# A change to a kernel

A Trainium2 kernel in raw Bass. Each change is traced through the code before it is run; then its result is given, and at the end why.

## The inputs

From the reference program:

~~~python
D_MODEL = 1024
BATCH = 1
SEQ = 1024
DEPTH = 2
CHUNK = 64
BRANCH_WIDTH = D_MODEL // 2
N_BRANCHES = 4
HEAD_DIM = 64
N_Q_HEADS = BRANCH_WIDTH // HEAD_DIM
N_KV_HEADS = 2
Q_PER_KV = N_Q_HEADS // N_KV_HEADS
KV_WIDTH = N_KV_HEADS * HEAD_DIM
WINDOW = 128
WINDOW_CHUNKS = WINDOW // CHUNK
ROPE_THETA = 10000.0
POOL_WINDOWS = (2, 4, 8, 16)
N_POOL_GROUPS = len(POOL_WINDOWS)
POOL_GROUP = BRANCH_WIDTH // N_POOL_GROUPS
SGU_CHUNK = 128
N_SGU_GROUPS = 4
SGU_GROUP = BRANCH_WIDTH // N_SGU_GROUPS
CONV_WIDTH = 31
EPS = 1e-6
_SIZES = (
    BRANCH_WIDTH, KV_WIDTH, KV_WIDTH, BRANCH_WIDTH,
    BRANCH_WIDTH, BRANCH_WIDTH,
    BRANCH_WIDTH, BRANCH_WIDTH, BRANCH_WIDTH,
    BRANCH_WIDTH, BRANCH_WIDTH, BRANCH_WIDTH,
    N_BRANCHES * D_MODEL,
)
IN_WIDTH = int(sum(_SIZES))
SPLIT_POINTS = tuple(int(v) for v in np.cumsum(_SIZES)[:-1])
kernel_name = "hybrid_parallel_gated_streaming_block"
_drawn_inputs = setup_inputs
def setup_inputs(seed: int = 0) -> dict:
    key = jax.random.key(seed)
    ks = jax.random.split(key, 20)
    f32 = jnp.float32
    nrm = lambda k, shape, s: jax.random.normal(k, shape, f32) * s
    L, W = DEPTH, BRANCH_WIDTH
    return {
        "x": nrm(ks[0], (BATCH, SEQ, D_MODEL), 1.0),
        "norm_g": 1.0 + nrm(ks[1], (L, D_MODEL), 0.05),
        "w_in": nrm(ks[2], (L, D_MODEL, IN_WIDTH), D_MODEL ** -0.5),
        "q_norm_g": 1.0 + nrm(ks[3], (L, HEAD_DIM), 0.05),
        "k_norm_g": 1.0 + nrm(ks[4], (L, HEAD_DIM), 0.05),
        "attn_sinks": nrm(ks[5], (L, N_Q_HEADS), 0.5),
        "pool_mix": nrm(ks[6], (L, N_POOL_GROUPS, POOL_GROUP, POOL_GROUP), POOL_GROUP ** -0.5),
        "pool_scale": 1.0 + nrm(ks[7], (L, W), 0.1),
        "sgu_ln_g": 1.0 + nrm(ks[8], (L, W), 0.05),
        "sgu_ln_b": nrm(ks[9], (L, W), 0.02),
        "sgu_w": nrm(ks[10], (L, N_SGU_GROUPS, SGU_CHUNK, SGU_CHUNK), SGU_CHUNK ** -0.5),
        "sgu_b": 1.0 + nrm(ks[11], (L, N_SGU_GROUPS, SGU_CHUNK), 0.1),
        "conv_w": nrm(ks[12], (L, CONV_WIDTH, W), CONV_WIDTH ** -0.5),
        "conv_b": nrm(ks[13], (L, W), 0.02),
        "conv_ln_g": 1.0 + nrm(ks[14], (L, W), 0.05),
        "conv_ln_b": nrm(ks[15], (L, W), 0.02),
        "w_branch": nrm(ks[16], (L, N_BRANCHES, W, D_MODEL), W ** -0.5),
        "w_out": nrm(ks[17], (L, D_MODEL, D_MODEL), D_MODEL ** -0.5),
    }
def setup_inputs(seed=0):
    import zlib
    import numpy as np
    out = dict(_drawn_inputs(seed))
    spreads = {}
    factors = {'q_norm_g': 8.0,
     'k_norm_g': 8.0,
     'attn_sinks': 8.0,
     'sgu_ln_g': 3.358,
     'sgu_ln_b': 7.84,
     'conv_b': 5.627,
     'conv_ln_g': 3.896,
     'conv_ln_b': 8.0}
    for name, (base, spread) in spreads.items():
        noise = np.random.default_rng([zlib.crc32(name.encode()), seed]).standard_normal(out[name].shape)
        drawn = base * np.exp(spread * noise) if base else spread * noise
        out[name] = __import__('jax').numpy.asarray(drawn.astype(out[name].dtype))
    for name, factor in factors.items():
        out[name] = (out[name] * factor).astype(out[name].dtype)
    return out
~~~

## The kernel

This version passes the check below. Parts that the changes do not touch are left out, as marked.

~~~python
from contextlib import ExitStack
import concourse.bass as bass
from concourse import mybir
from concourse.alu_op_type import AluOpType as ALU
F32 = mybir.dt.float32
F32R = mybir.dt.float32r
ACT = mybir.ActivationFunctionType
AX = mybir.AxisListType
P = 128
LAYERS = 2
D = 1024
SEQ = 1024
W = 512
HD = 64
CHUNK = 64
# ... lines 16 to 19 left out
HALF = 512
# ... lines 21 to 23 left out
POOL_W = (2, 4, 8, 16)
POOL_PAD = 16
PW = POOL_PAD + SEQ
EPS = 1e-6
SCALE = HD ** -0.5
NEG = -1e30
UK = 4
# ... lines 31 to 37 stand in the diff
C_CLG = C_CB + WT
C_CLB = C_CLG + WT
C_PS = C_CLB + WT
C_SG = C_PS + WT
C_SB = C_SG + WT
C_SINK = C_SB + WT
# ... lines 44 to 51 left out
STAGES = (("Q", 2), ("U", 2), ("ZC", 2), ("MC", 4), ("GLU", 4), ("ZA", 2), ("MA", 4), ("P", 2), ("ZB", 2), ("MB", 4),
          ("ZD", 2), ("MD", 4), ("O", 4))
MERGES = ("MC", "MA", "MB", "MD")
GATES = ("ZC", "ZA", "ZB", "ZD")
PROD = ("p1", "p6", "p5", "p7", "p2", "p3", "p4")
BLOCKS = ("B11", "B12", "B22", "B21")
BANK_OF = {"p1": "a", "p6": "b", "p5": "c", "p7": "d", "p2": "a", "p3": "c", "p4": "d",
           "B11": "b", "B12": "a", "B22": "c", "B21": "d"}
TAKEN_BEFORE = {"p1": 0, "p6": 0, "p5": 0, "p7": 0, "p2": 1, "p3": 1, "p4": 1,
                "B11": 1, "B12": 2, "B22": 2, "B21": 2}
TAKES = {"U": (2, 2, 2, 2), "GLU": (2, 1, 3, 3), "P": (2, 1, 2, 2), "Q": (2, 1, 2, 2), "O": (2, 2, 2, 2)}
TAKES.update({st: (3, 2, 3, 3) for st in MERGES}, **{st: (2, 2, 3, 3) for st in GATES})
SQUASHED = {"U": 0, "Q": 0, "P": 0, "GLU": 1, "O": 0}
SQUASHED.update({st: 3 for st in MERGES}, **{st: 4 for st in GATES})
FIRST_OUT = ("w11", "w21", "w12", "w22")
FIRST_BANK = {(0, 0): "b", (0, 1): "a", (1, 0): "d", (1, 1): "c"}
def blocks(st, i):
    return ("B11", "B21", "B12", "B22") if (st, i) == ("MD", 3) else BLOCKS
def schedule():
    unit, form, step, last, freed, bank, squashed, sums = {}, {}, {}, {}, {}, {}, {}, {}
# ... lines 72 to 79 left out
    for name, n in STAGES:
        merge = name in MERGES
        for i in range(n):
            bank[name, i], squashed[name, i], sums[name, i] = dict(count), n_sq, n_sum
            for q in ("w11", "w21", "w22", "w12") + (("bA", "bB") if merge else ()):
                unit[name, i, q] = len(unit)
            if (name, i) == ("O", 0):
# ... lines 87 to 94 left out
            for q in PROD + (("bA", "bB") if merge else ()):
                form[name, i, q] = len(form)
            for q in PROD + (blocks(name, i) if merge else ()):
                step[name, i, q] = len(step)
            for q in PROD:
                last[form[name, i, q]] = step[name, i, q]
            freed[unit[name, i, "w11"]] = form[name, i, "p5"]
            freed[unit[name, i, "w21"]] = form[name, i, "p7"]
            freed[unit[name, i, "w12"]] = form[name, i, "p2"]
            freed[unit[name, i, "w22"]] = form[name, i, "p4"]
# ... lines 105 to 113 left out
    return unit, form, step, last, freed, bank, count, squashed, n_sq, sums, n_sum
UNIT, FORM, STEP, LAST, FREED, BANK, BANK_N, SQ, SQ_N, SUM, SUM_N = schedule()
UNITS, FORMS, STEPS = len(UNIT), len(FORM), len(STEP)
CONV_GLU, CONV_ZA, CONV_MA, CONV_P, CONV_ZB = 10, 6, 16, 6, 2
def hybrid_block(nc, x, wstream, cols, rows, sgu_wt, pool_mix, rope, ident_in, edge_in, x_rows, out):
    ctx = ExitStack()
    with ctx:
        cursor = [(nc.sbuf_base + 31) // 32 * 32]
        def place(name, shape, dt, at=None):
# ... lines 123 to 130 left out
        def sem(name):
            return ctx.enter_context(nc.semaphore(name))
        fhi = [place(f"fhi{s}", [P, UK, HALF], F32R) for s in range(7)]
        flo = [place(f"flo{s}", [P, UK, HALF], F32R) for s in range(7)]
# ... lines 135 to 137 left out
        OPERAND = {"p1": S_B11, "p6": S_F6, "p5": S_F5, "p2": S_B21, "p7": S_F7, "p3": S_B22, "p4": S_F4}
# ... lines 139 to 211 left out
        st = place("st", [P, 8, 8], F32)
# ... lines 213 to 215 left out
        allp = place("allp", [P, LAYERS, C_N], F32)
# ... lines 217 to 223 left out
        acc = ctx.enter_context(nc.psum_tensor("acc", [P, 2, SEQ], F32))
        aux = ctx.enter_context(nc.psum_tensor("aux", [P, 2, SEQ], F32))
        BANK_AP = dict(a=acc[:, 0, 0:HALF], b=acc[:, 0, HALF:SEQ], c=acc[:, 1, 0:HALF], d=acc[:, 1, HALF:SEQ])
        qd = nc.dram_tensor("qd", (P, WT, SEQ), F32).ap()
        rd = nc.dram_tensor("rd", (LAYERS, TT, P), F32).ap()
# ... lines 229 to 244 left out
        q_loaded = [sem(f"q_loaded{i}") for i in range(2)]
        o_stored = [sem(f"o_stored{i}") for i in range(2)]
        o_loaded = sem("o_loaded")
        m_stored = [sem(f"m_stored{i}") for i in range(4)]
        m_added = [sem(f"m_added{i}") for i in range(4)]
        m_loaded = [sem(f"m_loaded{i}") for i in range(4)]
# ... lines 251 to 256 stand in the diff
        lo_made = sem("lo_made")
        step_done = sem("step_done")
        taken = {k: sem(f"taken_{k}") for k in "abcd"}
        squashed = sem("squashed")
        xsq_ready = sem("xsq_ready")
        xsq_added = sem("xsq_added")
# ... lines 263 to 331 left out
        X_DONE = [(0, 0), (0, 1), (1, 0), (1, 1)]
        for i in range(1, 4):
            X_DONE += [(2 * i + 1, 1), (2 * i, 0), (2 * i, 1), (2 * i + 1, 0)]
# ... lines 335 to 340 left out
        def begins_sum(n):
            return X_DONE[n] in ((0, 0), (0, 1))
# ... lines 343 to 346 left out
        FORM_SRC = {"B11": (x11, S_B11), "B22": (x22, S_B22), "B21": (x21, S_B21), "F5": (x11, S_F5),
# ... lines 348 to 363 left out
        def stepped(L, *key):
            return L * STEPS + STEP[key] + 1
        def split(L, *key):
            return L * FORMS + FORM[key] + 1
        def bank_n(L, bank, key, k=0):
            return L * BANK_N[bank] + BANK[key][bank] + k
# ... lines 370 to 384 left out
        def x_block(k, t):
            return XQ[k // UK, t][:, k % UK, :]
# ... lines 387 to 415 left out
        def _(sp):
            def load_unit(L, *key):
                u = L * UNITS + UNIT[key]
                if u >= RAWS:
                    before = u - RAWS
                    sp.wait_ge(lo_made, before // UNITS * FORMS + FREED[before % UNITS] + 1)
                sp.dma_start(raw[:, u % RAWS, :], wstream[u]).then_inc(raw_loaded[u % RAWS], 16)
# ... lines 423 to 426 left out
            def store_blocks(L, st, i):
                for n, q in enumerate(BLOCKS):
                    bank = BANK_OF[q]
                    sp.wait_ge(taken[bank], bank_n(L, bank, (st, i), {"B11": 2, "B12": 3, "B22": 3, "B21": 3}[q]))
                    r, t = PLACE[q]
                    sp.dma_start(md[2 * i + r, t], prev[:, n, :]).then_inc(m_stored[n], 16)
            def store_q(L, i):
                sp.wait_ge(roped, 3 * L + 2 + i)
# ... lines 435 to 439 left out
            def load_q(L, m):
                for p in range(2):
                    sp.wait_ge(q_stored[p], 16 * 8 * (L + 1))
                if m >= 2:
                    sp.wait_ge(scored, L * TT + m - 1)
# ... lines 445 to 447 left out
            def store_o(L, m):
                sp.wait_ge(o_ready, L * TT + m + 1)
                sp.dma_start(od[m], ost[:, m % 2, :, :].rearrange("p j c -> p (j c)")).then_inc(o_stored[m % 2], 16)
            def load_x(k):
                for t in (1, 0):
                    sp.dma_start(x_block(k, t), x[k * P:(k + 1) * P, t * HALF:(t + 1) * HALF]
                                 ).then_inc(x_first if (k, t) == (0, 1) else x_loaded[k], 16)
                    if (k, t) == (0, 1):
                        load_unit(0, "VS", 0)
                        sp.dma_start(allp[:], cols).then_inc(cols_loaded, 16)
                if k:
                    load_unit(0, "VS", k)
            def load_row(t):
                if t >= 4:
                    sp.wait_ge(rows_squared, t - 3)
# ... lines 463 to 468 left out
            load_rows(sp, 0)
            sp.wait_ge(norms_stored, 16)
            sp.dma_start(spreads[:], rd[0:1].rearrange("o t p -> o (t p)").partition_broadcast(P)
                         ).then_inc(spread_loaded, 16)
            for L in range(LAYERS):
# ... lines 474 to 478 left out
                if L == 0:
                    sp.dma_start(ident[:], ident_in).then_inc(ident_loaded, 16)
# ... lines 481 to 498 left out
                for i in range(4):
# ... lines 500 to 508 left out
                    if i == 3:
                        sp.wait_ge(step_done, stepped(L, "MC", 3, "B21"))
                        for p in range(2):
                            sp.wait_ge(o_stored[p], 16 * 4 * (L + 1))
                        for m in range(TT):
                            sp.dma_start(oc[:, :, m * P:(m + 1) * P], od[m].rearrange("p (j c) -> p j c", j=WT)
# ... lines 515 to 520 left out
                sp.wait_ge(pv_done, L * TT + TT)
                sp.dma_start(edge[:], edge_in).then_inc(edge_loaded, 16)
                for i in range(2):
                    if i == 0:
                        sp.wait_ge(taken["d"], bank_n(L, "d", ("MA", 2), 3))
                    else:
                        sp.wait_ge(taken["b"], bank_n(L, "b", ("MA", 3), 2))
                    sp.dma_start(pmix[i][:], pool_mix[L, 1 - i]).then_inc(mix_loaded[i], 16)
# ... lines 529 to 535 left out
                for i in range(4):
                    if i == 1:
                        sp.wait_ge(gated, first_gated(L, "ZD"))
                        for bank in "bcd":
                            sp.wait_ge(taken[bank], bank_n(L, bank, ("MD", 0)))
                        for n in range(4):
                            sp.wait_ge(m_added[n], 16 * adds_before(L, "MD"))
                        for d in range(6):
                            for t in range(2):
                                sp.dma_start(merged_block(d, t), md[d, t]).then_inc(mx_loaded[d], 16)
                        for n, q in enumerate(BLOCKS):
                            r, t = PLACE[q]
                            sp.dma_start(prev[:, n, :], md[6 + r, t]).then_inc(m_loaded[n], 16)
                    load_pair(L, "MD", i)
                load_pair(L, "O", 0)
                load_pair(L, "O", 1)
                sp.wait_ge(step_done, stepped(L, "MD", 3, "B22"))
                src = x if L == 0 else out
                if L:
                    for p in range(2):
                        sp.wait_ge(x_stored[p], 16 * KT * L)
                for i in range(4):
                    if i > 1:
                        load_pair(L, "O", i)
                    for k in ((0, 1), (2, 3), (4, 5), (6, 7))[i]:
# ... lines 561 to 566 stand in the diff
                u = L * UNITS + UNIT[key]
                if key[0] == "P":
                    pool.wait_ge(folded, folded_n(L, *key[1:]))
                else:
                    pool.wait_ge(raw_loaded[u % RAWS], 16 * (u // RAWS + 1))
                return raw[:, u % RAWS, :]
# ... lines 573 to 581 left out
            def add_block(L, st, i, q):
                n = BLOCKS.index(q)
                bank = BANK_OF[q]
                pool.wait_ge(taken[bank], bank_n(L, bank, (st, i), {"B11": 2, "B12": 3, "B22": 3, "B21": 3}[q]))
                if (st, i) == ("MA", 0):
                    pool.wait_ge(m_stored[n], 16 * 4 * (L + 1))
                elif i == 0:
# ... lines 589 to 595 left out
            for L in range(LAYERS):
# ... lines 597 to 601 left out
                for st, n in STAGES:
                    for i in range(n):
                        if (st, i) == ("O", 0):
# ... lines 605 to 623 left out
                        low(L, w21, st, i, "p7")
# ... lines 625 to 631 left out
                        low(L, w22, st, i, "p4")
# ... lines 633 to 637 left out
        def _(pe):
            def three(dst, hi, lo, slot, kt0, first, last, cols=slice(0, HALF), resumed=False, half=None):
                for k in range(UK):
                    if half and k == UK // 2:
                        half()
                    wh = whi[:, slot, k * P:(k + 1) * P]
                    wl = wlo[:, slot, k * P:(k + 1) * P]
                    for n, (w, m) in enumerate(((wh, hi), (wh, lo), (wl, hi))):
                        mm = nc.tensor.matmul(dst, w, m[:, kt0 + k, cols], start=first and k == 0 and n == 0,
                                              stop=last and k == UK - 1 and n == 2, skip_group_check=resumed)
                return mm
            def pair(L, st, i, between=None):
                between = between or {}
                for q in PROD + (blocks(st, i) if st in MERGES else ()):
                    if q in between:
                        between[q]()
                    bank = BANK_OF[q]
                    name = {"B11": "bA", "B12": "bA", "B22": "bB", "B21": "bB"}.get(q, q)
                    slot = (L * FORMS + FORM[st, i, name]) % SLOTS
                    half = None
                    if (st, i) == ("Q", 0):
                        if q == "p1":
                            pe.wait_ge(form_ready, form_n(L, RESTS, "B22", 1))
                        pe.wait_ge(form_ready, form_n(L, RESTS, NEEDS[q], 0))
                        def half(q=q):
                            pe.wait_ge(form_ready, form_n(L, RESTS, NEEDS[q], 1))
                        pe.wait_ge(vs_taken, 8 * L + (6 if bank in "ab" else 8))
                    if (st, i) == ("O", 1) and q in ("p6", "p5", "p7", "p4"):
# ... lines 666 to 672 stand in the diff
                    else:
                        t = PLACE[q][1]
                        if q == "B11":
                            pe.wait_ge(gated, first_gated(L, "Z" + st[1]))
                        mm = three(BANK_AP[bank], bhi, blo, slot, 0, True, True, slice(t * HALF, (t + 1) * HALF))
                    mm.then_inc(step_done, 1)
            def token_major(L):
                for k in range(KT):
# ... lines 681 to 685 left out
                    for n_tile, (kx, tile) in enumerate(work):
# ... lines 687 to 694 left out
                        slot = (L * FORMS + FORM["VS", kx]) % SLOTS
                        s = X_SLOT[kx // UK, tile // 4]
                        at = slice(tile % 4 * P, (tile % 4 + 1) * P)
                        for m, (h, w) in enumerate(((fhi, whi), (flo, whi), (fhi, wlo))):
                            mm = nc.tensor.matmul(tile_bank(tile), h[s][:, kx % UK, at], w[:, slot, :],
                                                  start=kx == 0 and m == 0, stop=kx == KT - 1 and m == 2)
                        if k == KT - 1 and n_tile == 3:
                            mm.then_inc(half_done, 1)
                        if tile == 3:
                            mm.then_inc(step_done, 1)
            def keys_values(L):
                for k in range(4):
                    pe.wait_ge(lo_made, split(L, "KV", k))
                    slot = (L * FORMS + FORM["KV", k]) % SLOTS
                    for tile in range(TT):
                        if k == 0 and tile % 4 == 0:
                            pe.wait_ge(vs_taken, 8 * L + 2 + tile // 2)
                        for e in range(2):
                            kx = 2 * k + e
                            s = X_SLOT[kx // UK, tile // 4]
                            at = slice(tile % 4 * P, (tile % 4 + 1) * P)
                            w_at = slice(e * 2 * P, (e + 1) * 2 * P)
                            for m, (h, w) in enumerate(((fhi, whi), (flo, whi), (fhi, wlo))):
                                mm = nc.tensor.matmul(kv_bank(tile), h[s][:, kx % UK, at], w[:, slot, w_at],
                                                      start=kx == 0 and m == 0 and tile % 2 == 0,
                                                      stop=kx == KT - 1 and m == 2, skip_group_check=True)
                    mm.then_inc(step_done, 1)
            def token_sums(L):
                pe.wait_ge(taken["d"], L * BANK_N["d"])
                pe.wait_ge(xsq_added, 2 * (KT - 1))
                for n in range(TT):
                    mm = nc.tensor.matmul(acc[:, 1, HALF + n:HALF + n + 1], sumsq[:, n * P:(n + 1) * P],
                                          ones[:, 0:1], start=True, stop=True)
                mm.then_inc(tok_summed, 1)
# ... lines 729 to 734 left out
            def turn_k(L):
                pe.wait_ge(ident_loaded, 16)
                pe.wait_ge(kv_taken, 16 * (L + 1))
                for t in range(TT):
                    mm = nc.tensor.transpose(aux[:, 0, t * P:(t + 1) * P], krow[:, t, :], ident[:])
                mm.then_inc(turned, 1)
            def sgu_mix(L, groups):
# ... lines 742 to 748 left out
                for g in groups:
                    for n in range(TT):
                        mm = nc.tensor.matmul(aux[:, g % 2, n * P:(n + 1) * P], vs[g // 2][:, g % 2, n, :],
                                              sgt[:, g, :], start=True, stop=True)
                    mm.then_inc(sgu_mixed, 1)
            def head_sums(L, n):
# ... lines 755 to 760 left out
                for t in range(2):
                    at = slice(t * HALF, (t + 1) * HALF)
                    nc.tensor.matmul(aux[:, n % 2, at], block_ones[:], sqh[n][:, at], start=True, stop=False)
                    mm = nc.tensor.matmul(aux[:, n % 2, at], block_ones[:], tmp_r[n][:, at], start=False, stop=True)
                mm.then_inc(qk_summed, 1)
            def scores(L, m):
# ... lines 767 to 773 left out
                for e in range(2):
                    for jp in range(2):
                        n = 2 * e + jp
                        for g in range(2):
                            rows_g = slice(g * HD, (g + 1) * HD)
                            keys = ks[rows_g, :] if e == 0 else kt[rows_g, m * P:(m + 1) * P]
                            mm = nc.tensor.matmul(aux[:, 0, g * HALF + n * P:g * HALF + (n + 1) * P],
                                                  qs[rows_g, m % 2, e, 2 * jp:2 * jp + 2, :],
                                                  keys, start=True, stop=True)
                mm.then_inc(scored, 1)
            def turn_probs(L, m):
# ... lines 785 to 787 left out
                for n in range(8):
                    mm = nc.tensor.transpose(aux[:, 1, n * P:(n + 1) * P], prob[:, n, :], ident[:])
                mm.then_inc(p_turned, 1)
            def weigh_values(L, m):
                pe.wait_ge(pt_ready, L * TT + m + 1)
                for e in range(2):
                    for g in range(2):
                        n = 4 * g + 2 * e
                        v = vst[:, m % 2, g * HD:(g + 1) * HD] if e == 0 else vt[:, m, g * HD:(g + 1) * HD]
                        mm = nc.tensor.matmul(aux[g * HD:(g + 1) * HD, 1, e * 4 * CHUNK:(e + 1) * 4 * CHUNK], v,
                                              probt[:, n:n + 2, :], start=True, stop=True)
                mm.then_inc(pv_done, 1)
            def fold(L, i, names):
                pe.wait_ge(mix_loaded[i], 16 * (L + 1))
                for q in names:
# ... lines 803 to 808 left out
                    for k in range(UK):
                        mm = nc.tensor.matmul(aux[:, 0, at + k * P:at + (k + 1) * P],
                                              raw[:, u % RAWS, k * P:(k + 1) * P],
                                              pmix[i][:, int(q in ("w21", "w22")), :], start=True, stop=True)
                    mm.then_inc(fold_done, 1)
            def conv_ones(done):
                for t in range(2):
                    at = slice(t * HALF, (t + 1) * HALF)
                    nc.tensor.matmul(aux[:, 0, at], ones_r[:], csum_hi[:, at], start=True, stop=False)
                    mm = nc.tensor.matmul(aux[:, 0, at], ones_r[:], csum_lo[:, at], start=False, stop=True)
                mm.then_inc(done, 1)
# ... lines 820 to 827 left out
            def first_out(L):
                for q in FIRST_OUT:
                    half, tile = {"w11": (0, 0), "w21": (0, 1), "w12": (1, 0), "w22": (1, 1)}[q]
                    pe.wait_ge(lo_made, split(L, "O", 0, q))
                    slot = (L * FORMS + FORM["O", 0, q]) % SLOTS
                    for t in range(2):
# ... lines 834 to 836 left out
                        bank = FIRST_BANK[tile, t]
                        if half == 0:
                            pe.wait_ge(taken[bank], bank_n(L, bank, ("O", 0)))
                        s = MIX_SLOT[operand[t]]
                        three(BANK_AP[bank], fhi[s], flo[s], slot, 0, half == 0, half == 1).then_inc(step_done, 1)
# ... lines 842 to 889 left out
        def _(act):
            def copy(dst, src):
                return nc.scalar.activation(dst, src, ACT.Copy)
            def high(f):
# ... lines 894 to 897 left out
                if f >= SLOTS:
                    old = f - SLOTS
                    act.wait_ge(step_done, old // FORMS * STEPS + LAST[old % FORMS] + 1)
                name = key[-1]
                if name in ("p6", "p5", "p7", "p3"):
                    act.wait_ge(sums_made, sum_n(L, key[0], key[1], {"p5": 1, "p6": 2, "p7": 3, "p3": 4}[name]))
# ... lines 904 to 965 left out
            def form_rounded(L, *parts):
                for q, n in parts:
                    src, slot = FORM_SRC[q]
                    if q in ("F5", "F6"):
                        act.wait_ge(step_done, stepped(L, "KV", 1))
                    elif q in ("F7", "B21"):
                        act.wait_ge(step_done, stepped(L, "KV", 2 + n))
                    else:
                        act.wait_ge(step_done, stepped(L, "VS", 3))
# ... lines 975 to 979 left out
                    copy(fhi[slot][:, at, :], src[:, at, :]).then_inc(form_hi, 1)
            def begin_pair(L, st, i, after=None):
                act.wait_ge(step_done, stepped(L, st, i, "p1"))
# ... lines 983 to 987 left out
            def squash(L, st, i, q, func):
                bank, k, buf = {"C22": ("d", 1, y1[:]), "C12": ("c", 2, v1[:]), "C21": ("d", 2, xs_of(st, i))}[q]
                if st not in MERGES:
                    buf = BANK_AP[{"C22": "b", "C12": "c", "C21": "d"}[q]]
                act.wait_ge(taken[bank], bank_n(L, bank, (st, i), k))
                nc.scalar.activation(buf, buf, func).then_inc(squashed, 1)
            def squash_first(L, st, i, func):
                act.wait_ge(step_done, stepped(L, st, i, "p2"))
                if st == "GLU" and i:
                    act.wait_ge(taken["d"], bank_n(L, "d", (st, i)))
# ... lines 998 to 1001 left out
            def branch_rounded(L, st, i, q, src):
                r, t = {"C11": (0, 0), "C22": (1, 1), "C12": (0, 1), "C21": (1, 0)}[q]
                if q == "C11":
                    act.wait_ge(taken["a"], bank_n(L, "a", (st, i), 2))
# ... lines 1006 to 1081 left out
            def take_kv(L, c):
                act.wait_ge(rms_turned, 16 * (L + 1))
                act.wait_ge(step_done, stepped(L, "KV", 3))
# ... lines 1085 to 1090 left out
            def square_a(L, n):
                if n:
                    st, i = QK_AT[n]
                    act.wait_ge(taken["a"], bank_n(L, "a", (st, i), 2))
                    act.wait_ge(taken["c"], bank_n(L, "c", (st, i), 2))
# ... lines 1096 to 1102 left out
            def square_b(L, n):
                st, i = QK_AT[n]
                act.wait_ge(taken["d"], bank_n(L, "d", (st, i), 2))
# ... lines 1106 to 1144 left out
            def mix_rounded(L, q, ds):
                if q == "F4":
                    act.wait_ge(step_done, stepped(L, "O", 0, "w21", 1))
                else:
                    act.wait_ge(step_done, stepped(L, "MD", 3, SLOT_LEFT[q]))
                for e in ds:
                    if q[0] == "F":
                        act.wait_ge(mix_formed, L * len(MIX_FORMS) + MIX_FORMS.index((q, e)) + 1)
                    else:
                        d, t = mix_src(q, e)
                        b = {(0, 0): "B11", (0, 1): "B12", (1, 1): "B22", (1, 0): "B21"}[d % 2, t]
                        bank = BANK_OF[b]
                        act.wait_ge(taken[bank], bank_n(L, bank, ("MD", d // 2), 2 if b == "B11" else 3))
                    copy(fhi[MIX_SLOT[q]][:, e, :], mix_part(q, e)).then_inc(mix_hi, 1)
# ... lines 1159 to 1179 left out
            for L in range(LAYERS):
# ... lines 1181 to 1201 left out
                act.wait_ge(step_done, stepped(L, "VS", 7))
# ... lines 1203 to 1218 left out
                def plain_pair(st, i, first=None, after=None):
                    begin_pair(L, st, i, after)
                    for q in ("p7", "p2", "p3", "p4"):
                        if q == "p2" and first:
                            act.wait_ge(step_done, stepped(L, st, i, "p2"))
# ... lines 1224 to 1235 left out
                plain_pair("Q", 1, first_of(qlo[1]), {
                    "p1": lambda: (square_a(L, 1), square_b(L, 1)),
                    "p6": lambda: (sgu_scales(), inverse_root(L, 0)),
                    "p7": lambda: (square_high(L, 1), swap_k(L)),
                    "p3": lambda: load_rope(L), "p4": lambda: normal_vsb(L)})
# ... lines 1241 to 1248 left out
                for i in range(4):
                    begin_pair(L, "GLU", i)
                    next_high(L, "GLU", i, "p7")
# ... lines 1252 to 1255 left out
                    next_high(L, "GLU", i, "p4")
# ... lines 1257 to 1262 left out
                for i in range(2):
                    def first(i=i):
                        copy(pt[tile_of("P", i, 0)][:, POOL_PAD:POOL_PAD + HALF], BANK_AP["a"]).then_inc(taken["a"], 1)
                    plain_pair("P", i, first, None if i else {
                        "p5": lambda L=L: take_folded(L, 1, ("w11", "w21")),
                        "p7": lambda L=L: take_folded(L, 1, ("w22", "w12"))})
# ... lines 1269 to 1305 left out
                merge_pair(L, "MD", 3, {"p1": lambda: mixes(("B11", range(4))),
                                        "p7": lambda: mixes(("F5", range(4))),
                                        "p2": lambda: mixes(("B21", (0, 1))),
                                        "p3": lambda: mixes(("B22", (0, 1))),
                                        "C21": lambda: mixes(("B12", range(4))),
                                        "bA": lambda: mixes(("B21", (2, 3)), ("B22", (2,)))})
# ... lines 1312 to 1317 stand in the diff
                def square_x(*ns):
                    if L + 1 < LAYERS:
                        for n in ns:
                            if n == 0:
                                act.wait_ge(mix_ready, mix_n(L, "F7", 3))
                            x_squared(n, x_block(*X_DONE[n]))
# ... lines 1324 to 1327 left out
                next_high(L, "O", 0, "w11")
                mixes(("F7", range(4)), ("F6", range(4)))
                next_high(L, "O", 0, "w21")
                store_x(0)
                next_high(L, "O", 0, "w12")
                store_x(1)
                store_x(2)
                next_high(L, "O", 0, "w22")
                store_x(3)
                def next_rounded(i, q, ks):
                    if L + 1 < LAYERS and i == 3:
                        act.wait_ge(step_done, stepped(L, "O", 3, q))
# ... lines 1340 to 1342 left out
                for i in range(1, 4):
                    begin_pair(L, "O", i, {"p1": lambda: square_x(0, 1), "p6": lambda: mixes(("F4", range(4))),
                                           "p5": lambda: square_x(2, 3)} if i == 1 else
                               {"p5": lambda i=i: next_rounded(i, "p5", (0, 1, 2, 3))})
                    next_high(L, "O", i, "p7")
                    new_x(4 * i)
                    next_high(L, "O", i, "p2")
                    new_x(4 * i + 1)
                    next_rounded(i, "p2", (4,))
                    next_high(L, "O", i, "p3")
                    new_x(4 * i + 2)
                    next_rounded(i, "p2", (5,))
                    next_high(L, "O", i, "p4")
                    new_x(4 * i + 3)
# ... lines 1357 to 1362 stand in the diff
                return nc.vector.tensor_tensor(out, a, b, ALU.mult)
            def add(out, a, b):
                return nc.vector.tensor_tensor(out, a, b, ALU.add)
            def sub(out, a, b):
                return nc.vector.tensor_tensor(out, a, b, ALU.subtract)
            def scaled(out, a, s, b, op):
                return nc.vector.scalar_tensor_tensor(out=out, in0=a, scalar=s, in1=b, op0=ALU.mult, op1=op)
            def square_added(n):
                half = X_DONE[n][1]
# ... lines 1372 to 1380 left out
            def x_rest(L, k, t):
                dve.wait_ge(x_hi, x_turn(L, k, t) + 1)
                s = X_SLOT[k // UK, t]
                scaled(flo[s][:, k % UK, :], x_block(k, t), allp[:, L, C_G + k:C_G + k + 1],
                       fhi[s][:, k % UK, :].bitcast(F32), ALU.subtract).then_inc(x_ready, 1)
            def h_scale(L, k, t):
# ... lines 1387 to 1390 left out
                scaled(x_block(k, t), x_block(k, t), allp[:, L, C_G + k:C_G + k + 1], norm, ALU.mult
                       ).then_inc(h_scaled, 1)
            def rest_b22(L):
                for n in range(2):
                    at = slice(2 * n, 2 * n + 2)
                    dve.wait_ge(b22_copied, 2 * L + n + 1)
                    sub(flo[S_B22][:, at, :].rearrange("p k t -> p (k t)"), x22[:, at, :].rearrange("p k t -> p (k t)"),
                        acc[:, 1 - n, :]).then_inc(form_ready, 1)
            def form(L, q):
                for n in range(2):
                    at = slice(2 * n, 2 * n + 2)
                    b11, b12, b22, b21 = (b[:, at, :] for b in (x11, x12, x22, x21))
                    dve.drain()
                    if q == "F5":
                        op = sub(b11, b11, b12)
                    elif q == "F7":
                        op = sub(b12, b22, b12)
                    elif q == "F6":
# ... lines 1409 to 1412 left out
            def form_rest(L, *parts):
                for q, n in parts:
                    src, slot = FORM_SRC[q]
                    at = slice(2 * n, 2 * n + 2)
                    dve.wait_ge(form_hi, form_n(L, HIGHS, q, n))
                    sub(flo[slot][:, at, :], src[:, at, :], fhi[slot][:, at, :].bitcast(F32)).then_inc(form_ready, 1)
# ... lines 1419 to 1421 left out
            def square_low(L, n):
                dve.wait_ge(qk_high, 3 * L + n + 1)
                sub(tmp_r[n][:], tmp[n][:], sqh[n][:].bitcast(F32)).then_inc(qk_low, 1)
# ... lines 1425 to 1435 left out
            def rotate_q(L, i):
                a_, b_, root, sine = qlo[i], qhi[i], aux[:, 1 - i, :], aux[:, i, 0:HALF]
                a_sine, b_sine = aux[:, i, HALF:SEQ], tmp[1 + i][:, 0:HALF]
                def table(t):
                    at = slice(t * HALF, (t + 1) * HALF)
# ... lines 1441 to 1445 left out
                def turn(t):
                    at = slice(t * HALF, (t + 1) * HALF)
# ... lines 1448 to 1453 left out
                def join(t):
                    at = slice(t * HALF, (t + 1) * HALF)
# ... lines 1456 to 1467 left out
            def sum_x(L, st, i):
                x_ = xs_of(st, i)
                dve.wait_ge(taken["a"], bank_n(L, "a", (st, i), 1))
                dve.wait_ge(step_done, stepped(L, st, i, "p6"))
                add(x_, x_, BANK_AP["b"]).then_inc(taken["b"], 1)
            def sum_v(L, st, i):
                dve.wait_ge(step_done, stepped(L, st, i, "p5"))
                dve.drain()
                add(v1[:], xs_of(st, i), BANK_AP["c"]).then_inc(taken["c"], 1)
            def sum_22(L, st, i, dst):
                dve.wait_ge(step_done, stepped(L, st, i, "p7"))
                dve.drain()
                scaled(dst, v1[:], -1.0, BANK_AP["d"], ALU.subtract).then_inc(taken["d"], 1)
            def sum_12(L, st, i, dst):
                dve.wait_ge(step_done, stepped(L, st, i, "p3"))
                dve.drain()
                return add(dst, v1[:], BANK_AP["c"])
            def sum_21(L, st, i, dst):
                dve.wait_ge(step_done, stepped(L, st, i, "p4"))
# ... lines 1487 to 1512 left out
            def gate_rest(L, st, i, q, src):
# ... lines 1514 to 1519 left out
                if q == "C11":
                    sub(blo[:, j, at], src(j)[:, at], bhi[:, j, at].bitcast(F32)).then_inc(gated, 1)
                else:
                    bank = {"C22": "b", "C12": "c", "C21": "d"}[q]
                    sub(blo[:, j, at], BANK_AP[bank], bhi[:, j, at].bitcast(F32)).then_inc(taken[bank], 1)
# ... lines 1525 to 1558 left out
            def merge_block(L, st, i, q):
                n = BLOCKS.index(q)
                bank = BANK_OF[q]
# ... lines 1562 to 1569 left out
                if q == "B11":
                    dve.wait_ge(taken["a"], bank_n(L, "a", (st, i), 2))
                else:
                    dve.wait_ge(squashed, squash_n(L, st, i, {"B22": 1, "B12": 2, "B21": 3}[q]))
                dve.wait_ge(step_done, stepped(L, st, i, q))
                if st != "MD":
                    mul(dst, gate_buf, BANK_AP[bank]).then_inc(taken[bank], 1)
                else:
# ... lines 1578 to 1585 left out
                    add(merged_block(d, t), merged_block(d, t), BANK_AP[bank]).then_inc(taken[bank], 1)
# ... lines 1587 to 1601 left out
            def row_max(L, m):
# ... lines 1603 to 1613 left out
                sub(st[:, SDIFF, :], st[:, NMAX, :], nsink[:]).then_inc(rowmax, 1)
# ... lines 1615 to 1663 left out
            for L in range(LAYERS):
# ... lines 1665 to 1739 left out
                for i in range(2):
# ... lines 1741 to 1762 left out
                    dve.wait_ge(step_done, stepped(L, "U", i, "p2"))
# ... lines 1764 to 1803 left out
                for i in range(4):
# ... lines 1805 to 1822 left out
                    dve.wait_ge(taken["a"], bank_n(L, "a", ("GLU", i), 2))
# ... lines 1824 to 1836 left out
                dve.wait_ge(step_done, stepped(L, "MA", 3, "B21"))
# ... lines 1838 to 1854 left out
                dve.wait_ge(taken["a"], bank_n(L, "a", ("P", 0), 2))
# ... lines 1856 to 1870 left out
                dve.wait_ge(taken["a"], bank_n(L, "a", ("P", 1), 2))
# ... lines 1872 to 1886 left out
                def sum_low(n):
                    dve.wait_ge(csum_high, 2 * L + n + 1)
                    sub(csum_lo[:], cv[WT], csum_hi[:].bitcast(F32)).then_inc(csum_low, 1)
# ... lines 1890 to 1906 left out
                def invert(e):
                    dve.wait_ge(d_root, L + 1)
                    at = slice(e * 256, (e + 1) * 256)
# ... lines 1910 to 1919 left out
                def mix_rest(q, ds):
                    for e in ds:
# ... lines 1922 to 1924 left out
                        sub(flo[s][:, e, :], mix_part(q, e), fhi[s][:, e, :].bitcast(F32)
                            ).then_inc(mix_ready, 1)
                def mix_form(q, ds):
                    for e in ds:
                        dve.drain()
                        dst = mix_part(q, e)
                        if q == "F5":
                            op = sub(dst, merged_block(e, 0), merged_block(e, 1))
                        elif q == "F7":
                            op = sub(dst, merged_block(e + 4, 1), dst)
                        elif q == "F6":
# ... lines 1936 to 1953 left out
                def squares_behind(n):
                    if L + 1 < LAYERS and n >= 0:
                        square_added(n)
                def first_x(n):
                    d, t = X_DONE[n]
                    bank = FIRST_BANK[d, t]
                    dve.wait_ge(xin_loaded[d], 32 * (L + 1))
                    dve.wait_ge(step_done, stepped(L, "O", 0, ("w12", "w22")[d], t))
                    add(x_block(d, t), x_block(d, t), BANK_AP[bank]).then_inc(taken[bank], 1)
# ... lines 1963 to 1971 left out
                sum_x(L, "O", 1)
                sum_v(L, "O", 1)
                mix_rest("F4", all4)
                def next_rest(i, *ks):
                    if L + 1 < LAYERS and i == 3:
# ... lines 1977 to 1979 left out
                for i in range(1, 4):
                    if i == 1:
                        sum_22(L, "O", 1, BANK_AP["b"])
                        for n in range(3):
                            squares_behind(n)
                    else:
                        for e in range(2):
                            dve.wait_ge(xin_loaded[2 * i + e], 32 * (L + 1))
                        sum_x(L, "O", i)
                        squares_behind(4 * i - 2)
                        sum_v(L, "O", i)
                        squares_behind(4 * i - 1)
                    next_rest(i, 0)
                    if i > 1:
                        sum_22(L, "O", i, BANK_AP["b"])
                    dve.drain()
                    add(x_block(2 * i + 1, 1), x_block(2 * i + 1, 1), BANK_AP["b"]).then_inc(taken["b"], 1)
                    if i == 1:
                        squares_behind(3)
                    next_rest(i, 1)
                    dve.wait_ge(step_done, stepped(L, "O", i, "p2"))
                    add(x_block(2 * i, 0), x_block(2 * i, 0), BANK_AP["a"]).then_inc(taken["a"], 1)
                    squares_behind(4 * i)
                    next_rest(i, 2)
                    sum_12(L, "O", i, BANK_AP["c"])
                    dve.drain()
                    add(x_block(2 * i, 1), x_block(2 * i, 1), BANK_AP["c"]).then_inc(taken["c"], 1)
# ... lines 2007 to 2015 stand in the diff
                    next_rest(3, 4, 5, 6, 7)
                    for t in range(2):
                        dve.wait_ge(x_stored[t], 16 * KT * (L + 1))
def column_tiles():
    names = ["q", "k", "v", "za", "p", "zb", "u", "vs", "zc", "ga", "gb", "zd"]
    sizes = [W, P, P, W, W, W, W, W, W, W, W, W]
    at = dict(zip(names, [sum(sizes[:i]) for i in range(len(sizes))]))
    return at, sum(sizes)
def kernel(**inputs):
# ... lines 2025 to 2028 left out
    at, merge0 = column_tiles()
# ... lines 2030 to 2041 left out
    for l in range(LAYERS):
# ... lines 2043 to 2079 left out
    assert wstream.shape[0] == LAYERS * UNITS
# ... lines 2081 to 2083 left out
    for l in range(LAYERS):
# ... lines 2085 to 2098 left out
    rows = np.ascontiguousarray(a["sgu_b"].reshape(LAYERS, W))
    sgu_wt = np.ascontiguousarray(a["sgu_w"].transpose(0, 3, 1, 2))
    pool_mix = np.ascontiguousarray(a["pool_mix"].reshape(LAYERS, 2, 2, P, P).transpose(0, 1, 3, 2, 4))
# ... lines 2102 to 2106 left out
        np.tile(t.astype(np.float32).T, (4, 1)) for t in (np.cos(ang), np.sin(ang))]))
# ... lines 2108 to 2120 left out
~~~

## The check

Each version is built for the chip and then run in the instruction-level simulator with its race detector on. The run must end, and the outputs must be finite and agree with the reference within bounds. A version can fail by a data race, a semaphore race, a deadlock, NaN or inf, wrong values, a read of memory that it has not written, or a refusal by the build. The simulator fills memory that was never written with NaN and refuses most reads of bytes that still belong to an earlier tile.

## Change 1, to the kernel above

~~~diff
--- before.py
+++ after.py
@@ -31,7 +31,7 @@
 UW = UK * P
 RAWS = 6
 SLOTS = 4
-WARMUP = 18
+WARMUP = 15
 C_G = 0
 C_CW = C_G + KT
 C_CB = C_CW + WT * TAPS
@@ -251,6 +251,9 @@
         mx_loaded = [sem(f"mx_loaded{i}") for i in range(6)]
         xin_loaded = [sem(f"xin_loaded{i}") for i in range(KT)]
         x_stored = [sem(f"x_stored{t}") for t in range(2)]
+        end_done = sem("end_done")
+        end_added = sem("end_added")
+        end_stored = sem("end_stored")
         consts_made = sem("consts_made")
         sums_made = sem("sums_made")
         hi_made = sem("hi_made")
@@ -561,6 +564,10 @@
                         for p in range(2):
                             sp.dma_start(x_block(k, p), src[k * P:(k + 1) * P, p * HALF:(p + 1) * HALF]
                                          ).then_inc(xin_loaded[k], 16)
+            sp.wait_ge(end_added, 1)
+            d, t = X_DONE[15]
+            sp.dma_start(out[d * P:(d + 1) * P, t * HALF:t * HALF + HALF // 2], x_block(d, t)[:, 0:HALF // 2]
+                         ).then_inc(end_stored, 16)
         @block.gpsimd
         def _(pool):
             def loaded(L, *key):
@@ -666,7 +673,14 @@
                         pe.wait_ge(mix_ready, mix_n(L, {"p6": "F6", "p5": "F5", "p7": "F7", "p4": "F4"}[q], 3))
                     pe.wait_ge(lo_made, split(L, st, i, name))
                     pe.wait_ge(taken[bank], bank_n(L, bank, (st, i), TAKEN_BEFORE[q]))
-                    if q in PROD:
+                    if (L, st, i, q) == (LAYERS - 1, "O", 3, "p4"):
+                        s = OPERAND[q]
+                        for e in range(2):
+                            at = slice(e * HALF // 2, (e + 1) * HALF // 2)
+                            mm = three(BANK_AP[bank][:, at], fhi[s], flo[s], slot, 0, False, True, at, resumed=True)
+                            if e == 0:
+                                mm.then_inc(end_done, 1)
+                    elif q in PROD:
                         s = OPERAND[q]
                         mm = three(BANK_AP[bank], fhi[s], flo[s], slot, 0, q not in ("p2", "p4"), True,
                                    resumed=q in ("p2", "p4"), half=half)
@@ -1312,6 +1326,11 @@
                 def store_x(n):
                     d, t = X_DONE[n]
                     bank = X_BANK[d, t]
+                    if (L, n) == (LAYERS - 1, 15):
+                        act.wait_ge(taken[bank], bank_n(L, bank, ("O", d // 2), 2))
+                        act.dma_start(out[d * P:(d + 1) * P, t * HALF + HALF // 2:(t + 1) * HALF],
+                                      x_block(d, t)[:, HALF // 2:HALF]).then_inc(x_stored[t], 16)
+                        return
                     act.wait_ge(taken[bank], bank_n(L, bank, ("O", d // 2), 1 if d < 2 else 2))
                     act.dma_start(out[d * P:(d + 1) * P, t * HALF:(t + 1) * HALF], x_block(d, t)
                                   ).then_inc(x_stored[t], 16)
@@ -1357,6 +1376,7 @@
                 next_rounded(3, "p2", (6, 7))
             for t in range(2):
                 act.wait_ge(x_stored[t], 16 * LAYERS * KT)
+            act.wait_ge(end_stored, 16)
         @block.vector
         def _(dve):
             def mul(out, a, b):
@@ -2007,9 +2027,16 @@
                     sub(x_block(2 * i + 1, 0), x_block(2 * i + 1, 0), xs_of("O", i))
                     squares_behind(4 * i + 1)
                     next_rest(i, 3)
+                    left = slice(0, HALF)
+                    if (L, i) == (LAYERS - 1, 3):
+                        left, at = slice(HALF // 2, HALF), slice(0, HALF // 2)
+                        dve.wait_ge(end_done, 1)
+                        dve.drain()
+                        sub(x_block(7, 0)[:, at], x_block(7, 0)[:, at], BANK_AP["d"][:, at]).then_inc(end_added, 1)
                     dve.wait_ge(step_done, stepped(L, "O", i, "p4"))
                     dve.drain()
-                    sub(x_block(2 * i + 1, 0), x_block(2 * i + 1, 0), BANK_AP["d"]).then_inc(taken["d"], 1)
+                    sub(x_block(2 * i + 1, 0)[:, left], x_block(2 * i + 1, 0)[:, left], BANK_AP["d"][:, left]
+                        ).then_inc(taken["d"], 1)
                 if L + 1 < LAYERS:
                     squares_behind(14)
                     squares_behind(15)
~~~

### Trace

1. The hunks in order.
- `WARMUP = 18` becomes 15. Its users are not printed.
- Three new semaphores: `end_done`, `end_added`, `end_stored`.
- SP, after its layer loop: waits `end_added` ≥ 1, then stores columns 0:256 of `x_block(7, 0)` to `out`.
- PE, `pair`: p4 of the last O pair splits into two 256-column halves of bank d, with `end_done` raised between them.
- ACT, `store_x`: block 15 of the last layer stores only columns 256:512.
- ACT end: waits `end_stored` ≥ 16.
- DVE: the last subtraction of bank d splits into a left part after `end_done` and a right part after `step_done`.

2. WARMUP. Does the smaller count alter data or a semaphore? The lines that use it are left out. The name suggests idle matmuls that warm the array, but nothing printed shows them, so no finding rests on this.

3. Which block is number 15? `X_DONE` starts with four pairs, then each i adds `(2i+1,1), (2i,0), (2i,1), (2i+1,0)`. For i = 3 entries 12 to 15 are (7,1), (6,0), (6,1), (7,0). So d, t = 7, 0, which matches DVE's `x_block(7, 0)`. The row range is 896:1024. SP covers output columns 0:256, ACT `t * HALF + HALF // 2:(t + 1) * HALF` = 256:512. They are disjoint and together cover the old 0:512, so nothing is left unstored.

4. Store counts. `x_stored[0]` must reach `16 * LAYERS * KT` = 256 at the end of ACT. In layer 1, ACT still issues eight stores with t = 0, block 15 included at half width, each raising 16. The total is unchanged. SP's store raises `end_stored`, from one DMA only, and the ACT wait for 16 is its full count. The Trainium skill, "DMA: Bandwidth & Descriptors", takes only the full 16 as landed data, and that is what is waited for. Closed.

5. Is SP's store ordered after its source and against older writes of `out`? DVE writes columns 0:256 and attaches `end_added`; SP waits for 1. The only increment stands under `(L, i) == (LAYERS - 1, 3)`, so it happens once. Layer 0's store to the same rows is covered by SP's earlier `sp.wait_ge(x_stored[p], 16 * KT * L)`. SP's load of `x_block(7, 0)` from `out` raised `xin_loaded[7]`, which DVE waited for (`xin_loaded[2 * i + e]`, e = 1) before its arithmetic. Nothing later on SP is blocked by the new wait, since it is the last code of that function.

6. Does PE still accumulate properly? p7 writes bank d with `first` true, and p4 uses first = False. The new calls pass `False, True, at, resumed=True`: no start, stop at k = 3, n = 2, group check skipped. `three` uses `cols` for the moving operand, and the destination is `BANK_AP["d"][:, at]`, so moving columns and output columns agree at 256. Each half is 4 × 3 = 12 matmuls, adding to p7's columns whose bits p7 set. `half` is None, as it is set only for ("Q", 0). Each half lies within one bank. The values are right.

7. PE increments. `mm.then_inc(end_done, 1)` sits on the last matmul of e = 0. After the loop `mm` is the last of e = 1 and takes `step_done`. One increment of each, on different instructions. The step count of layer 1 is unchanged, so users of `stepped` see the same numbers.

8. DVE's own ordering. Before the left subtraction comes `sub(x_block(2 * i + 1, 0), x_block(2 * i + 1, 0), xs_of("O", i))`, which writes the same block. The new code has `dve.wait_ge(end_done, 1)`, then `dve.drain()`, and only then the read of the block. The right part has its own drain and touches columns 256:512 only. `taken["d"]` still rises once, on the right part; ACT's new branch waits for `bank_n(L, bank, ("O", 3), 2)`, the value of the old line for d = 7. The `X_BANK` table is left out, so its entry for (7, 0) is not visible here.

9. Deadlock? PE does not wait for DVE between the halves. DVE waits for `end_done`, which PE raises after its ordinary p4 waits `lo_made` and `taken["d"]`; those depend on work DVE issued before. SP and ACT only follow. No cycle arises from the added waits.

10. The bank between the halves. Bank d is `acc[:, 1, HALF:SEQ]`, 512 fp32 = 2048 bytes, exactly one PSUM bank over 128 partitions. What may DVE do while PE runs e = 1? After `end_done` = 1, DVE executes
`sub(x_block(7, 0)[:, at], x_block(7, 0)[:, at], BANK_AP["d"][:, at])`,
which reads bytes 0:1024 of bank d on all quadrants. PE goes straight on with twelve matmuls into bytes 1024:2048 of the same bank, without any wait. The next order between the engines is `step_done`, which covers only the right subtraction.

11. Are disjoint columns enough? Byte ranges do not overlap, so there is no ordinary read-write clash. The Trainium skill, "PSUM — Partial Sum Buffer", says a TensorE write and a VectorE read of one bank and quadrant at the same time collide even at disjoint columns, raising an error and mostly giving the reader wrong data. Both accesses here span all four quadrants.

12. Do they overlap in time? Twelve matmuls of 256 columns at about 109 ns warm (256/2.4 + 2.5) take roughly 1.3 µs after `end_done`. DVE has only a semaphore and a drain to pass before a 256-column read of a few hundred nanoseconds. Even when DVE lags, no line makes it begin after `step_done`. So the conflict is open on every reading and occurs on the expected schedule.

13. Does another printed handover already read a bank while PE writes it? In `pair`, each product raises `step_done` on its last matmul into the bank, and the next product into that bank waits `taken[bank]`. `token_major` raises `half_done` after the last k of four tiles. The printed handovers thus keep readers and PE in different banks, which makes this access new in kind. The three extra semaphores and the 256-wide operands break no rule that is visible.

14. Weighing. Values, counts, store coverage and waits all close. The one fault is the read of bank d's left half beside PE's writes of its right half, ordered by nothing. The forecast is a failure as a PSUM bank conflict. The remaining doubt is whether the checker compares by bank or only by bytes; by bytes alone the version would pass.

Verdict before the run: it fails with a data race (chance of passing: 32 in 100).

### Result

The version failed with a data race.

~~~text
PsumBankConflict: PSUM bank conflict (core 0): DVE READ(acc) and the earlier PE WRITE(acc) both use PSUM bank 3, partitions 0-31, and nothing orders them: the earlier instruction is PE instruction #9255 and engine DVE is only synchronized with PE instructions through #9243.
Prior Instruction I-14473 :  PE Matmult out=[dt.float32@acc_set+1792:[[2048, 128], [1, 256]]] in=[dt.float32r@fhi3_52_set+1792:[[2048, 128], [1, 256]], dt.float32r@wlo_76_set+896:[[2048, 128], [1, 128]]] start_tensor_calc=False stop_tensor_calc=True tile_size=(128, 128) tile_position=(0, 0)  update:S[step_done]++1
Current Instruction I-21877 : DVE TensorTensor out=[dt.float32@x21_69_set+1536:[[2048, 128], [1, 256]]] in=[dt.float32@x21_69_set+1536:[[2048, 128], [1, 256]], dt.float32@acc_set+1536:[[2048, 128], [1, 256]]] op=AluOpType.subtract  update:S[end_added]++1
~~~

## Trying a fix

Steps 10 to 12 found this: the DVE subtraction raising `end_added` reads `acc` from 1536 after `end_done` (PE #9243), while #9255 still writes 1792 onward, all PSUM bank 3. The second half needs another bank; `b` is free once `taken["b"]` reaches its second take.

~~~diff
--- before.py
+++ after.py
@@ -678,5 +678,8 @@
                         for e in range(2):
                             at = slice(e * HALF // 2, (e + 1) * HALF // 2)
-                            mm = three(BANK_AP[bank][:, at], fhi[s], flo[s], slot, 0, False, True, at, resumed=True)
+                            if e == 1:
+                                pe.wait_ge(taken["b"], bank_n(L, "b", (st, i), 2))
+                            mm = three(BANK_AP[(bank, "b")[e]][:, at], fhi[s], flo[s], slot, 0, e == 1, True, at,
+                                       resumed=e == 0)
                             if e == 0:
                                 mm.then_inc(end_done, 1)
@@ -2028,5 +2031,5 @@
                     squares_behind(4 * i + 1)
                     next_rest(i, 3)
-                    left = slice(0, HALF)
+                    left, last_bank = slice(0, HALF), "d"
                     if (L, i) == (LAYERS - 1, 3):
                         left, at = slice(HALF // 2, HALF), slice(0, HALF // 2)
@@ -2034,7 +2037,9 @@
                         dve.drain()
                         sub(x_block(7, 0)[:, at], x_block(7, 0)[:, at], BANK_AP["d"][:, at]).then_inc(end_added, 1)
+                        sub(x_block(7, 0)[:, left], x_block(7, 0)[:, left], BANK_AP["d"][:, left])
+                        last_bank = "b"
                     dve.wait_ge(step_done, stepped(L, "O", i, "p4"))
                     dve.drain()
-                    sub(x_block(2 * i + 1, 0)[:, left], x_block(2 * i + 1, 0)[:, left], BANK_AP["d"][:, left]
+                    sub(x_block(2 * i + 1, 0)[:, left], x_block(2 * i + 1, 0)[:, left], BANK_AP[last_bank][:, left]
                         ).then_inc(taken["d"], 1)
                 if L + 1 < LAYERS:
~~~

After `end_done` PE writes only bank b, so DVE may read both halves of bank d: p7 plus p4 left, p7 alone right. The right half of p4 starts afresh in b and is subtracted after `step_done` and a drain. Take counts stay unchanged. The new wait depends on DVE's add of (7, 1), which precedes p2's add, so no cycle arises. Left-out users of bank b remain the main risk. Chance of passing: 88 in 100.

The patched version passed the check.

The run confirms that no bank conflict and no other failure appears in the simulator; the patched version was not run on a chip. The patch cures the fault: the early left half and its separate store remain. In return, the second half of p4 now waits for bank b's second take, and its columns need two subtractions. `WARMUP = 15` was never tested alone. The printed lines show no other place to mend.

## Why change 1 failed

Between two engines, PSUM has to be ordered by bank and quadrant, not by address. The Trainium skill, "PSUM — Partial Sum Buffer", gives `PSUM_COLLISION` and mostly wrong data for a reader beside a TensorE write, disjoint columns included; that harm on a chip is not run here.

Before the change, DVE subtracted p4's bank d in one instruction after the wait for `step_done`, raised by the last matmul of p4, so no write of p4 remained.

The trace in hindsight. The forecast of a data race was right. Steps 10 to 12 decided it: one bank, an early read, and twelve matmuls that nothing ordered.

Step 14's doubt, whether the checker goes by bank or only by bytes, is settled: by bank. Steps 2 and 8 touch left-out lines, the users of `WARMUP` and the table `X_BANK`, and said so. Step 13's sentence on `token_major` also rests on left-out lines, the definition of `tile_bank`, and did not say so. The pass of the patched version, which keeps the split and the two stores, bears out the closing of counts and store coverage in steps 3 to 5 as far as the check sees.

To carry over. When two of TensorE, ScalarE and VectorE touch one PSUM bank and quadrant, look for a wait that orders the two accesses; disjoint columns do not separate them. A product split within one bank, so that a reader may start on one half early, is such a case.
